# A change to a kernel

A Trainium2 kernel in Tile. Each change is traced through the code before it is run; then its result is given, and at the end why.

## The inputs

From the reference program:

~~~python
D_MODEL = 2048
BATCH = 1
SEQ = 256
DEPTH = 2
CHUNK = 128
NORM_EPS = 1e-6
RET_HEADS = 4
RET_HEAD_DIM = 128
RET_WIDTH = RET_HEADS * RET_HEAD_DIM
RET_GN_EPS = 1e-6
ROPE_BASE = 10000.0
SSM_HEADS = 16
SSM_HEAD_DIM = 64
SSM_WIDTH = SSM_HEADS * SSM_HEAD_DIM
SSM_GROUPS = 2
SSM_STATE = 128
SSM_CONV = 4
SSM_CONV_DIM = SSM_WIDTH + 2 * SSM_GROUPS * SSM_STATE
SSM_NORM_EPS = 1e-5
RWKV_HEADS = 8
RWKV_HEAD_DIM = 64
RWKV_WIDTH = RWKV_HEADS * RWKV_HEAD_DIM
RWKV_DECAY_RANK = 96
RWKV_AAA_RANK = 96
RWKV_MV_RANK = 64
RWKV_GATE_RANK = 256
RWKV_LN_EPS = 64e-5
D_MIX = RET_WIDTH + SSM_WIDTH + RWKV_WIDTH
RET_COLS = 4 * RET_WIDTH
SSM_COLS = SSM_WIDTH + SSM_CONV_DIM + SSM_HEADS
RWKV_COLS = 3 * RWKV_WIDTH + RWKV_DECAY_RANK + RWKV_AAA_RANK + RWKV_GATE_RANK
SSM_OFF = RET_COLS
RWKV_OFF = RET_COLS + SSM_COLS
IN_COLS = RET_COLS + SSM_COLS + RWKV_COLS
D_FF = ((8 * D_MODEL + 3 * 256 - 1) // (3 * 256)) * 256
~~~

The reference program's inputs, by name, type and shape:

~~~text
x: float32 [1, 256, 2048]
norm_mix_w: float32 [2, 2048]
w_in_first: float32 [2048, 6608]
w_in_rest: float32 [1, 2048, 6672]
ssm_conv_w: float32 [2, 4, 1536]
ssm_conv_b: float32 [2, 1536]
ssm_dt_bias: float32 [2, 16]
ssm_a_log: float32 [2, 16]
ssm_d: float32 [2, 16]
ssm_norm_w: float32 [2, 1024]
rwkv_mu: float32 [2, 1984]
rwkv_mu_v: float32 [1, 64]
rwkv_w0: float32 [2, 512]
rwkv_w2: float32 [2, 96, 512]
rwkv_a0: float32 [2, 512]
rwkv_a2: float32 [2, 96, 512]
rwkv_v0: float32 [1, 512]
rwkv_v2: float32 [1, 64, 512]
rwkv_g2: float32 [2, 256, 512]
rwkv_k_k: float32 [2, 512]
rwkv_k_a: float32 [2, 512]
rwkv_r_k: float32 [2, 8, 64]
rwkv_ln_w: float32 [2, 512]
rwkv_ln_b: float32 [2, 512]
w_out: float32 [2, 2048, 2048]
norm_ffn_w: float32 [2, 2048]
ffn_w_gate: float32 [2, 2048, 5632]
ffn_w_up: float32 [2, 2048, 5632]
ffn_w_down: float32 [2, 5632, 2048]
final_norm_w: float32 [2048]
~~~

## The kernel

This version passes the check below. Parts that the changes do not touch are left out, as marked.

~~~python
import math
import numpy as np
import concourse.bass as bass
from concourse import mybir
F32 = mybir.dt.float32
F32R = mybir.dt.float32r
AF = mybir.ActivationFunctionType
ALU = mybir.AluOpType
PSUM = bass.MemoryType.PSUM
P = 128
D = 2048
SEQ = 256
DEPTH = 2
D_FF = 5632
NORM_EPS = 1e-6
SSM_EPS = 1e-5
RET_EPS = 1e-6
RWKV_EPS = 64e-5
EXP_HALF = math.exp(-0.5)
FFN_PARTS = [6, 5]
SEVEN = (2, 4, 5)
DOWN_SEVEN = (2, 5, 8, 14, 17, 19)
IN_ORDER = ["rs", "rk", "rr", "rv", "bc", "x0", "x1", "z0", "z1", "z2", "q", "k", "v", "g"]
OUT_ORDER = [0, 1, 2, 3]
IN_CM = {"rs", "rk", "rr", "rv", "bc", "x0", "x1"}
IN_W = {n: 512 for n in IN_ORDER}
IN_W.update(z0=360, z1=340, z2=340)
PP = {}
_off = 0
for _n, _w in (("nmw", 16), ("nfw", 16), ("cw", 48), ("cb", 12), ("mu", 16), ("w0", 4), ("a0", 4),
               ("kk", 4), ("ka", 4), ("rk", 4), ("lnw", 4), ("lnb", 4), ("v0", 4), ("snw", 8),
               ("dtb", 16), ("alog", 16), ("dsk", 16)):
    PP[_n] = (_off, _off + _w)
    _off += _w
NPP = _off
CC = {}
_off = 0
for _n, _w in (("ident", 128), ("mrw", 128), ("triu", 128), ("tril", 128), ("cos", 128),
               ("sin", 128), ("nsin", 128), ("ind8", 32), ("indt", 512), ("bones", 128)):
    CC[_n] = (_off, _off + _w)
    _off += _w
NCC = _off
class Trunk:
    def __init__(self, tc, A, ctx):
        self.tc, self.nc, self.A = tc, tc.nc, A
        ep = ctx.enter_context
        self.cp = ep(tc.tile_pool(name="cp", bufs=1))
        self.rp = ep(tc.tile_pool(name="rp", bufs=1))
        self.wp = ep(tc.tile_pool(name="wp", bufs=3))
        self.xp = ep(tc.tile_pool(name="xp", bufs=4))
        self.up = ep(tc.tile_pool(name="up", bufs=22))
        self.sp = ep(tc.tile_pool(name="sp", bufs=2))
        self.dp = ep(tc.tile_pool(name="dp", bufs=4, space=PSUM))
        self.mp = ep(tc.tile_pool(name="mp", bufs=4, space=PSUM))
        self.n = 0
        self.load = {"dve": 0.0, "act": 0.0, "pool": 0.0, "pe": 0.0}
        self.bg = {}
        self.delay = {}
        self.turn = 0
    def nm(self, s):
        self.n += 1
        return f"{s}_{self.n}"
    def U(self, dt=F32):
        t = self.up.tile([P, 1088], dt, tag="u", name=self.nm("u"))
        return t[:, :1040]
    def S(self, n, p=P):
        t = self.sp.tile([p, n], F32, tag=f"s{n}", name=self.nm("s"), bufs=4 if n in (8, 32, 256) else 1 if n > 256 else 2)
        return t
    def PS(self):
        t = self.mp.tile([P, 512], F32, tag="mx", name=self.nm("mx"))
        return t
    @staticmethod
    def _free(ap):
        r = 1
        for s in ap.shape[1:]:
            r *= s
        return r
    def tt(self, out, a, b, op, eng=None):
        if eng is None:
            self.load["dve"] += 0.06 + self._free(out) / 960.0
            self.nc.vector.tensor_tensor(out, a, b, op=op)
        else:
            self.load["pool"] += 0.1 + self._free(out) / 450.0
            self.nc.gpsimd.tensor_tensor(out, a, b, op=op)
    def ts(self, out, a, s1, op0, s2=None, op1=None):
        self.load["dve"] += 0.06 + self._free(out) / 960.0
        if op1 is None:
            self.nc.vector.tensor_scalar(out, a, s1, None, op0=op0)
        else:
            self.nc.vector.tensor_scalar(out, a, s1, s2, op0=op0, op1=op1)
    def stt(self, out, a, s, b, op0, op1):
        self.load["dve"] += 0.06 + self._free(out) / 960.0
        self.nc.vector.scalar_tensor_tensor(out, in0=a, scalar=s, in1=b, op0=op0, op1=op1)
    def act(self, out, in_, func, **kw):
        self.load["act"] += 0.2 + self._free(out) / 1400.0
        self.nc.scalar.activation(out, in_, func, **kw)
    def rec(self, out, in_):
        self.load["dve"] += 0.06 + self._free(out) / 120.0
        self.nc.vector.reciprocal(out, in_)
    def mm(self, out, lhsT, rhs, start=True, stop=True):
        self.load["pe"] += 4 * max(64, self._free(rhs)) / 2400.0
        self.nc.tensor.matmul(out, lhsT=lhsT, rhs=rhs, start=start, stop=stop)
    def tr(self, out, in_, ident):
        self.load["pe"] += max(64, self._free(ident)) / 2400.0
        self.nc.tensor.transpose(out, in_, ident)
    def cst(self, name, p=P):
        a, b = CC[name]
        return self.cc[:p, a:b]
    def par(self, l, name, i=None):
        a, b = PP[name]
        if i is None:
            return self.pp[l][:, a:b]
        return self.pp[l][:, a + i:a + i + 1]
    def queue(self, lane, gen):
        self.bg.setdefault(lane, []).append(gen)
        self.delay.setdefault(lane, 0)
    def step(self, lane):
        tasks = self.bg[lane]
        while tasks:
            try:
                self.delay[lane] = next(tasks[0]) or self.DEF.get(lane, 0)
                return True
            except StopIteration:
                tasks.pop(0)
        return False
    def pump(self):
        before = dict(self.load)
        spent = lambda: any(self.load[k] - before[k] >= c for k, c in self.CREDIT.items())
        lanes = [x for x in self.bg if self.bg[x]]
        for x in lanes:
            self.delay[x] -= 1
        self.turn += 1
        k = self.turn % max(len(lanes), 1)
        for x in lanes[k:] + lanes[:k]:
            while self.delay[x] <= 0 and self.step(x):
                if spent():
                    return
    def round(self):
        for x in self.bg:
            self.step(x)
    def setup(self):
        nc, A = self.nc, self.A
        self.plan()
        self.late = []
        self.pp = [self.cp.tile([P, NPP], F32, tag=f"pp{l}", name=f"pp{l}") for l in range(DEPTH)]
        self.cc = self.cp.tile([P, NCC], F32, tag="cc", name="cc")
        self.ident = self.cst("ident")
        self.negh = self.cp.tile([P, 32], F32, tag="negh", name="negh")[:, :16]
        nc.vector.memset(self.negh, -0.5)
        nc.scalar.dma_start(self.pp[0], A["pp"][0])
        one = self.U(mybir.dt.bfloat16)
        nc.vector.memset(one[:, :512], 1.0)
        ps = self.PS()
        for i in range(11):
            nc.tensor.matmul(ps, lhsT=one[:, :P], rhs=one[:, :512], start=i == 0, stop=i == 10)
        warm = self.S(1)
        self.act(warm, self.negh[:, 0:1], AF.Sigmoid)
        xt = []
        for g in range(4):
            t = self.U()
            xt.append(self.v4(t))
            for h in range(2):
                nc.sync.dma_start(t[:, h * 512:h * 512 + 512], A["xt"][g][:, h * 512:h * 512 + 512])
                self.fetch(min(2 * g + h + 1, self.RAW))
        self.xt = []
        for g in range(4):
            xh = self.xp.tile([P, 4, 256], F32R, tag="xh", name=self.nm("xh"))
            xl = self.xp.tile([P, 4, 256], F32R, tag="xl", name=self.nm("xl"))
            for k in range(4):
                w = self.par(0, "nmw", g * 4 + k)
                self.act(xh[:, k, :], xt[g][:, k, :], AF.Copy, scale=w)
                self.stt(xl[:, k, :], xt[g][:, k, :], w, xh[:, k, :].bitcast(F32), ALU.mult, ALU.subtract)
                if k % 2:
                    self.split(min(2 * g + k // 2 + 1, self.SPLIT))
            self.xt.append((xh, xl))
        nc.sync.dma_start(self.cc, A["cst"])
        self.ones = self.cp.tile([P, P], F32, tag="ones", name="ones")
        nc.gpsimd.memset(self.ones, 1.0)
        self.triu_r = self.cp.tile([P, P], F32R, tag="triur", name="triur")
        self.bones_r = self.cp.tile([P, P], F32R, tag="bonesr", name="bonesr")
        self.vf = self.cp.tile([P, 1040], F32, tag="vf", name="vf")
        self.sq = None
        self.res = [self.rp.tile([P, 2, 512], F32, tag=f"res{g}", name=f"res{g}") for g in range(4)]
        self.queue("x", self.first_squares(xt))
    def first_squares(self, xt):
        nc, A = self.nc, self.A
        for g in range(4):
            yield 2
            t = xt[g].rearrange("p a b -> p (a b)")
            self.act(t, t, AF.Square)
            if g:
                self.tt(self.sq, self.sq, t, ALU.add, eng="pool")
            else:
                self.sq = t
        for n in (512, 256):
            self.tt(self.sq[:, :n], self.sq[:, :n], self.sq[:, n:2 * n], ALU.add, eng="pool")
        self.small_weights(0)
        nc.gpsimd.tensor_copy(self.triu_r, self.cst("triu"))
        nc.gpsimd.tensor_copy(self.bones_r, self.cst("bones"))
        yield 16
        nc.sync.dma_start(self.pp[1], A["pp"][1])
        for g in range(4):
            yield 4
            nc.sync.dma_start(self.res[g], A["x"][g])
    def small_weights(self, l):
        nc, A = self.nc, self.A
        self.wa, self.g2 = self.U()[:, :1024], self.U()[:, :1024]
        nc.gpsimd.dma_start(self.wa[:, 0:512], A["rw2"][l])
        nc.gpsimd.dma_start(self.wa[:, 512:1024], A["ra2"][l])
        nc.gpsimd.dma_start(self.g2.rearrange("p (k c) -> p k c", k=2), A["rg2"][l])
    RAW, SPLIT = 5, 3
    def plan(self):
        seq, parts, done = [], [], []
        def plain(tiles, kind="n"):
            for t in tiles:
                parts.append((kind, len(seq)))
                seq.append(t)
                done.append(len(seq))
        def pairs(w, first, kps, seven):
            for kp in kps:
                t = [(w, (first + 2 * kp + j) * P * 1024, 512) for j in range(2)]
                if kp in seven:
                    parts.extend((f"s{j}", len(seq)) for j in range(3))
                    seq.extend(t)
                    done.extend([len(seq)] * 3)
                else:
                    plain(t, "c")
        for l in range(DEPTH):
            off = 0
            for n in (IN_W[name] for name in IN_ORDER):
                plain((f"win{l}", off + kp * 2 * P * n, n) for kp in range(8))
                off += D * n
            for g in range(4):
                plain(("wout", (l * 4 + g) * D * 512 + kp * 2 * P * 512, 512) for kp in range(8))
            f0 = 0
            for nf in FFN_PARTS:
                for f in range(f0, f0 + nf):
                    pairs("wgu", (l * 11 + f) * 16, range(8), SEVEN)
                lastp = f0 + nf == 11
                for g2 in range(2):
                    if lastp and l + 1 == DEPTH and g2:
                        for g in range(2):
                            plain(("wdown", g * 2 * nf * 2 * P * 512 + kp * 2 * P * 512, 512) for kp in range(2 * nf))
                    else:
                        pairs("wdp", (l * 2 + g2) * 44, range(2 * f0, 2 * (f0 + nf)), DOWN_SEVEN)
                f0 += nf
        self.seq, self.parts, self.done = seq, parts, done
        self.loaded, self.cast, self.used = [], [], 0
    @staticmethod
    def cuts(i, n):
        return [slice(0, n), slice(n, 2 * n)] if i == 0 else [slice(0, 2 * n)]
    def fetch(self, upto):
        while len(self.loaded) < min(upto, len(self.seq)):
            w, off, n = self.seq[len(self.loaded)]
            raw = self.wp.tile([P, 1024], F32, tag="raw", name=self.nm("raw"), bufs=self.RAW)
            src = self.A[w][off:off + 2 * P * n].rearrange("(p f) -> p f", p=P)
            for c in self.cuts(len(self.loaded), n):
                self.nc.sync.dma_start(raw[:, c], src[:, c])
            self.loaded.append(raw)
    def split(self, upto):
        nc = self.nc
        def halve(raw, cuts):
            wh = self.wp.tile([P, 1024], F32R, tag="wh", name=self.nm("wh"), bufs=self.SPLIT)
            wl = self.wp.tile([P, 1024], F32R, tag="wl", name=self.nm("wl"), bufs=self.SPLIT)
            for c in cuts:
                nc.scalar.activation(wh[:, c], raw[:, c], AF.Copy)
                nc.vector.tensor_tensor(wl[:, c], raw[:, c], wh[:, c].bitcast(F32), op=ALU.subtract)
            return wh, wl
        while len(self.cast) < min(upto, len(self.parts)):
            p = len(self.cast)
            kind, i = self.parts[p]
            raw = self.loaded[i]
            if kind == "n" and i >= len(self.seq) - 2 * FFN_PARTS[-1]:
                wh, wl = self.U(F32R), self.U(F32R)
                nc.scalar.activation(wh[:, :1024], raw, AF.Copy)
                nc.vector.tensor_tensor(wl[:, :1024], raw, wh[:, :1024].bitcast(F32), op=ALU.subtract)
                self.cast.append((wh, wl))
            elif kind == "n":
                self.cast.append(halve(raw, self.cuts(i, self.seq[i][2])))
            elif kind == "c":
                self.cast.append(halve(raw, [slice(0, 1024)]))
            elif kind == "s0":
                r1 = self.loaded[i + 1]
                u1, u2 = self.U(), self.U()
                h = lambda t, j: t[:, j * 512:(j + 1) * 512]
                v = lambda t: t[:, :1024].rearrange("p (a c) -> p a c", a=2)
                nc.vector.tensor_tensor(v(u1), v(raw), h(r1, 1).rearrange("p (o c) -> p o c", o=1).to_broadcast([P, 2, 512]),
                                        op=ALU.add)
                nc.vector.tensor_tensor(h(u2, 0), h(u1, 0), h(raw, 1), op=ALU.add)
                nc.vector.tensor_tensor(h(u2, 1), h(u2, 0), h(r1, 0), op=ALU.add)
                wh, wl = halve(raw, [slice(0, 1024)])
                b = self.U(F32R)
                nc.scalar.activation(h(b, 0), h(r1, 0), AF.Copy)
                nc.vector.tensor_tensor(h(b, 1), h(r1, 0), h(b, 0).bitcast(F32), op=ALU.subtract)
                self.cast.append((wh, wl, b))
                self.sums = (u1, u2)
                self.loaded[i + 1] = None
            else:
                self.cast.append(halve(self.sums[int(kind[1]) - 1][:, :1024], [slice(0, 1024)]))
            self.loaded[i] = None
    def wtile(self, kinds=("n",)):
        p = self.used
        assert self.parts[p][0] in kinds, (self.parts[p], kinds)
        upto = min(p + self.SPLIT - 1, len(self.parts))
        self.fetch(self.done[upto - 1])
        if len(self.cast):
            self.fetch(self.done[len(self.cast) - 1] + self.RAW)
        self.split(upto)
        self.fetch(self.done[upto - 1] + self.RAW)
        r = self.cast[p]
        self.cast[p] = None
        self.used += 1
        return r
    def dps(self):
        t = self.dp.tile([P, 512], F32, tag="dn", name=self.nm("dn"))
        return t
    CREDIT = {"dve": 0.35, "act": 0.9, "pool": 0.8, "pe": 0.8}
    DEF = {"ssm": 2, "ret": 2}
# ... lines 319 to 331 left out
                        o = ps[m // 2][:, (m % 2) * 256:(m % 2) * 256 + 256]
                        nc.tensor.matmul(o, lhsT=wh[:, c], rhs=xh, start=st and m % 2 == 0, stop=False)
                        nc.tensor.matmul(o, lhsT=wh[:, c], rhs=xl, start=False, stop=False)
                        nc.tensor.matmul(o, lhsT=wl[:, c], rhs=xh, start=False, stop=sp and m % 2 == 1)
                else:
                    c = slice(j * n, (j + 1) * n)
                    for t in range(2):
                        o = ps[t][:, :n]
                        x = slice(t * P, (t + 1) * P)
                        nc.tensor.matmul(o, lhsT=xh[:, x], rhs=wh[:, c], start=st, stop=False)
                        nc.tensor.matmul(o, lhsT=xl[:, x], rhs=wh[:, c], start=False, stop=False)
                        nc.tensor.matmul(o, lhsT=xh[:, x], rhs=wl[:, c], start=False, stop=sp)
                self.pump()
            self.flush()
        return ps
    def flush(self):
        for f in self.late:
            f()
        self.late = []
    def new_x(self):
        self.ssq = self.S(8)
        self.xt = []
        self.comb = {}
    def post_x(self, l, g, wname):
        xh = self.xp.tile([P, 4, 256], F32R, tag="xh", name=self.nm("xh"))
        xl = self.xp.tile([P, 4, 256], F32R, tag="xl", name=self.nm("xl"))
        src = lambda t, k: self.res[g][:, t, k * P:(k + 1) * P]
        scale = lambda k: self.par(l, wname, g * 4 + k)
        if wname == "nfw":
            for b in range(2):
                self.post_pair(2 * g + b, lambda t, k: src(t, 2 * b + k), lambda k: scale(2 * b + k),
                               xh[:, 2 * b:2 * b + 2, :], xl[:, 2 * b:2 * b + 2, :])
        else:
            self.transpose_split(src, xh, xl, scale)
        self.xt.append((xh, xl))
        self.squares(g)
    def post_pair(self, kp, src, scale, xh, xl):
        fl = lambda t: t.rearrange("p a b -> p (a b)")
        ps = self.PS()
        for k in range(2):
            for t in range(2):
                self.tr(ps[:, k * 256 + t * P:k * 256 + (t + 1) * P], src(t, k), self.ident)
        w = self.U()
        for k in range(2):
            self.act(w[:, k * 256:(k + 1) * 256], ps[:, k * 256:(k + 1) * 256], AF.Copy, scale=scale(k))
        self.act(fl(xh), w[:, :512], AF.Copy)
        self.tt(fl(xl), w[:, :512], fl(xh).bitcast(F32), ALU.subtract)
        if kp in SEVEN:
            self.comb[kp] = self.block_sums(w, "pool")
    def block_sums(self, w, eng):
        eng = None if eng == "dve" else eng
        a11, a21, a12, a22, s1, s2, s3, q = [w[:, i * P:(i + 1) * P] for i in range(8)]
        self.tt(s1, a21, a22, ALU.subtract, eng=eng)
        self.tt(s2, s1, a11, ALU.subtract, eng=eng)
        self.tt(s3, a11, a21, ALU.subtract, eng=eng)
        self.tt(q, a12, s2, ALU.add, eng=eng)
        c = self.U(F32R)
        self.act(c[:, 0:512], w[:, 512:1024], AF.Copy)
        self.tt(c[:, 512:1024], w[:, 512:1024], c[:, 0:512].bitcast(F32), ALU.subtract)
        return c
    def squares(self, g):
        sq = self.U()
        for t in range(2):
            self.act(sq[:, t * 512:(t + 1) * 512], self.res[g][:, t, :], AF.Square,
                     accum_out=self.ssq[:, t * 4 + g:t * 4 + g + 1])
    def transpose_split(self, src, xh, xl, scale):
        for b in range(2):
            ps = self.PS()
            for k in range(2):
                for t in range(2):
                    self.tr(ps[:, k * 256 + t * P:k * 256 + (t + 1) * P], src(t, 2 * b + k), self.ident)
            if scale is None:
                o = xh[:, 2 * b:2 * b + 2, :].rearrange("p a b -> p (a b)")
                self.act(o, ps, AF.Copy)
                self.tt(xl[:, 2 * b:2 * b + 2, :].rearrange("p a b -> p (a b)"), ps, o.bitcast(F32), ALU.subtract)
            else:
                for k in range(2):
                    s = scale(2 * b + k)
                    pk = ps[:, k * 256:(k + 1) * 256]
                    self.act(xh[:, 2 * b + k, :], pk, AF.Copy, scale=s)
                    self.stt(xl[:, 2 * b + k, :], pk, s, xh[:, 2 * b + k, :].bitcast(F32), ALU.mult, ALU.subtract)
    def rsqrt(self, out, in_, n, scale, eps):
        self.ts(out, in_, scale, ALU.mult, eps, ALU.add)
        self.tt(out, out, self.negh[:, :n], ALU.pow, eng="pool")
    def finish_x(self):
        nc = self.nc
        s2 = self.S(2)
        if self.sq is not None:
            ps = self.PS()
            for t in range(2):
                self.mm(ps[:, t:t + 1], self.sq[:, t * P:(t + 1) * P], self.ones[:, 0:1])
            self.ts(s2, ps[:, 0:2], 1.0, ALU.mult)
            self.sq = None
        else:
            nc.vector.tensor_reduce(s2, self.ssq.rearrange("p (t g) -> p t g", t=2), axis=mybir.AxisListType.X, op=ALU.add)
        self.rstd = self.S(3)
        self.rsqrt(self.rstd[:, 0:2], s2, 2, 1.0 / D, NORM_EPS)
    def begin(self, l, ps):
        self.finish_x()
        yield 2
        dg = self.S(256)
        for t in range(2):
            self.ts(dg[:, t * P:(t + 1) * P], self.ident, self.rstd[:, t:t + 1], ALU.mult)
        yield 1
        pb = self.PS()
        self.mm(pb[:, :256], self.ones, dg)
        self.rbc = self.U()[:, :257]
        self.act(self.rbc[:, :256], pb[:, :256], AF.Copy)
        yield from self.rwkv_small(l, self.evac_cm(ps, 1))
    def xs(self, k):
        h, lo = self.xt[k // 4]
        return h[:, k % 4, :], lo[:, k % 4, :]
    def evac_cm(self, ps, pad):
        t = self.U()
        v = t[:, :4 * (256 + pad)].rearrange("p (m c) -> p m c", m=4)
        self.nc.gpsimd.memset(v[:, :, 0:pad], 0.0)
        rb = self.rbc[:, 0:256].rearrange("p (o c) -> p o c", o=1).to_broadcast([P, 2, 256])
        for b in range(2):
            self.tt(v[:, 2 * b:2 * b + 2, pad:], ps[b].rearrange("p (m c) -> p m c", m=2), rb, ALU.mult)
        return v
    def v4(self, t):
        return t[:, :1024].rearrange("p (m c) -> p m c", m=4)
    def mix(self, l, pv, mi, out=None):
        d = self.v4(self.U())
        self.tt(d, pv[:, :, 0:256], pv[:, :, 1:257], ALU.subtract)
        yield
        s = self.v4(self.U() if out is None else out)
        for m in range(4):
            self.stt(s[:, m, :], d[:, m, :], self.par(l, "mu", mi + m), pv[:, m, 1:257], ALU.mult, ALU.add)
        yield
        return s
    def mm3(self, out, lhsT, rhs, start=True, stop=True):
        (lh, ll), (rh, rl) = lhsT, rhs
        parts = [(lh, rh)] + ([(lh, rl)] if rl is not None else []) + ([(ll, rh)] if ll is not None else [])
        for i, (x, y) in enumerate(parts):
            self.load["pe"] += self._free(y) / 2400.0
            self.nc.tensor.matmul(out, lhsT=x, rhs=y, start=start and i == 0, stop=stop and i == len(parts) - 1)
    def halves(self, src, n=1024):
        h, lo = self.U(F32R), self.U(F32R)
        self.act(h[:, :n], src, AF.Copy)
        self.tt(lo[:, :n], src, h[:, :n].bitcast(F32), ALU.subtract)
        return h, lo
    def lowrank(self, terms, fn):
        for b in range(2):
            ps = self.PS()
            for m in range(2):
                ct = 2 * b + m
                o = ps[:, m * 256:(m + 1) * 256]
                for i, (w, c, x, k, p) in enumerate(terms):
                    self.mm3(o, [h[p, c + ct * P:c + (ct + 1) * P] for h in w], [h[p, k * 256:(k + 1) * 256] for h in x],
                             start=i == 0, stop=i == len(terms) - 1)
            for m in range(2):
                fn(2 * b + m, ps[:, m * 256:(m + 1) * 256])
            yield
    def rwkv_small(self, l, pv):
        R = self.R = {}
        nc = self.nc
        wa = self.halves(self.wa)
        yield
        s = yield from self.mix(l, pv, 0)
        self.act(s[:96, 0, :], s[:96, 0, :], AF.Tanh)
        self.act(s[:, 2:4, :], s[:, 2:4, :], AF.Sigmoid)
        yield
        x = self.halves(s.rearrange("p m c -> p (m c)"))
        yield 2
        g2 = self.halves(self.g2)
        sg = self.U()
        sgv = sg.rearrange("p (a b) -> p a b", b=65)
        nc.gpsimd.memset(sgv[:, :, 0:1], 0.0)
        lo, hi, al = slice(0, 96), slice(96, 128), slice(0, 128)
        yield
        def fz(ct, o):
            self.act(sgv[:, ct * 4:ct * 4 + 4, 1:65], o.rearrange("p (a b) -> p a b", b=64), AF.Sigmoid,
                     bias=self.par(l, "w0", ct))
        yield from self.lowrank([(wa, 0, x, 0, lo)], fz)
        a = R["a"] = self.v4(self.U())
        def fa(ct, o):
            self.act(a[:, ct, :], o, AF.Sigmoid, bias=self.par(l, "a0", ct))
        yield from self.lowrank([(wa, 512, x, 1, lo)], fa)
        if l > 0:
            sv = R["sv"] = self.v4(self.U())
            def fv(ct, o):
                self.act(sv[:, ct, :], o, AF.Sigmoid, bias=self.par(l, "v0", ct))
            yield from self.lowrank([(wa, 0, x, 0, hi), (wa, 512, x, 1, hi)], fv)
        g = R["g"] = self.v4(self.U())
        def fg(ct, o):
            self.act(g[:, ct, :], o, AF.Copy)
        yield from self.lowrank([(g2, 0, x, 2, al), (g2, 512, x, 3, al)], fg)
        S = self.U()
        self.load["dve"] += 1.2
        d0 = self.U()
        nc.gpsimd.memset(d0, 1.0)
        nc.gpsimd.memset(d0.rearrange("p (a b) -> p a b", b=65)[:, :, 0:1], 0.0)
        nc.vector.tensor_tensor_scan(S, d0, sg, 0.0, ALU.mult, ALU.add)
        yield
        Sv = S.rearrange("p (a b) -> p a b", b=65)
        Sv4 = S.rearrange("p (c k b) -> p c k b", c=4, k=4)
        f = self.S(12)
        fv_ = f.rearrange("p (c k) -> p c k", c=4)
        self.tt(fv_, Sv4[:, :, 0:3, 64], Sv4[:, :, 0:3, 32], ALU.subtract)
        self.tt(fv_, fv_, Sv4[:, :, 1:4, 32], ALU.add)
# ... lines 533 to 543 left out
    def rwkv_k(self, l, pv):
# ... lines 545 to 589 left out
        AR = R["AR"] = [self.U()[:, :1024].rearrange("p (a s b) -> p a s b", a=8, s=2) for _ in range(2)]
        KB = R["KB"] = [self.U()[:, :1024].rearrange("p (a s b) -> p a s b", a=8, s=2) for _ in range(2)]
# ... lines 592 to 602 left out
        KT = R["KT"] = []
# ... lines 604 to 617 left out
    def rwkv_r(self, l, pv):
        R, nc = self.R, self.nc
        r = yield from self.mix(l, pv, 8)
        AR, KB = R["AR"], R["KB"]
# ... lines 622 to 625 left out
        AM = R["AM"] = []
# ... lines 627 to 666 left out
        bo = R["bo"] = self.v4(self.U())
        rh = self.halves(r.rearrange("p m c -> p (m c)"))
        yield 2
        for b in range(2):
            ps = self.PS()
            self.mm3(ps, (self.bones_r, None), [h[:, b * 512:(b + 1) * 512] for h in rh])
            self.act(bo[:, 2 * b:2 * b + 2, :].rearrange("p a b -> p (a b)"), ps, AF.Copy)
        yield
    def rwkv_inv(self, st):
        R, nc = self.R, self.nc
        d1, d2 = self.scr
        yield 3
        nc.sync.dma_start(d1, st.rearrange("p a b -> p (a b)"))
        F = self.U()
        Fv = F[:, :1024].rearrange("p (s t) -> p s t", s=32)
        for q in range(4):
            for e in range(2):
                nc.sync.dma_start(Fv[64 * e + 16 * q:64 * e + 16 * q + 16],
                                    d1[32 * q:32 * q + 32].rearrange("s (c t) -> c s t", t=32))
        X = self.U()
        Xv = X[:, :512].rearrange("p (j t) -> p j t", j=16)
        nc.gpsimd.memset(X[:, :512], 0.0)
        for e in range(2):
            nc.gpsimd.memset(X[64 * e:64 * e + 64, e:512:34], 1.0)
        T = self.U()
        yield 3
        for s in range(31):
            n, w = s // 2 + 1, 31 - s
            tv = T[:, :n * w].rearrange("p (j t) -> p j t", j=n)
            self.tt(tv, Xv[:, 0:n, s:s + 1].to_broadcast([P, n, w]),
                    Fv[:, s:s + 1, s + 1:32].to_broadcast([P, n, w]), ALU.mult)
            self.tt(Xv[:, 0:n, s + 1:32], Xv[:, 0:n, s + 1:32], tv, ALU.add)
            if s % 2:
                yield 1
        yield 4
        d2v = d2.rearrange("c (i e t) -> e c i t", e=2, t=32)
        for e in range(2):
            nc.sync.dma_start(d2v[e], Xv[64 * e:64 * e + 64])
        xt = []
        for i in range(2):
            t = self.U()
            nc.gpsimd.memset(t[:, :1024], 0.0)
            xt.append(t[:, :1024].rearrange("p (a b) -> p a b", b=P))
            for q in range(4):
                p = slice(32 * q, 32 * q + 32)
                nc.sync.dma_start(xt[i][p, :, p],
                                  d2[16 * q + 8 * i:16 * q + 8 * i + 8].rearrange("c (s t) -> s c t", t=32))
        yield 6
        R["XT"] = xt
        yield
    def rwkv_v(self, l, pv):
        R, nc = self.R, self.nc
        v = yield from self.mix(l, pv, 12, self.vf if l == 0 else None)
        if l > 0:
            d = self.v4(self.U())
            self.tt(d, self.v4(self.vf), v, ALU.subtract, eng="pool")
            yield
            self.tt(d, d, R["sv"], ALU.mult)
            yield
            self.tt(v, v, d, ALU.add)
            yield
        bo = R["bo"]
        self.tt(bo, bo, v, ALU.mult)
        yield
        VU = []
        for i in range(2):
            vu = self.U()[:, :1024].rearrange("p (c h d) -> p c h d", c=2, h=8)
            ps = self.PS()
            for hh in range(2):
                p = slice(64 * hh, 64 * hh + 64)
                for c in range(2):
                    for a in range(4):
                        tk = (2 * i + c) * 64
                        (self.mm if hh else self.tr)(ps[p, (c * 4 + a) * 64:(c * 4 + a) * 64 + 64],
                                                     v[p, a, tk:tk + 64], self.ident[p, p])
            for hh in range(2):
                p = slice(64 * hh, 64 * hh + 64)
                for c in range(2):
                    self.act(vu[p, c].rearrange("p (a h) d -> p a h d", h=2)[:, :, hh, :],
                             ps[p, c * 256:(c + 1) * 256].rearrange("p (a d) -> p a d", d=64), AF.Copy)
            VU += [vu[:, 0], vu[:, 1]]
            yield
        while "XT" not in R:
            yield 1
        yt = self.U()
        ytv = yt[:, :1024].rearrange("p (t a h d) -> p t a h d", t=2, a=4, h=2)
        AR, AM, XT, KT, f = R["AR"], R["AM"], R["XT"], R["KT"], R["f"]
        hp = [slice(0, 64), slice(64, 128)]
        S0 = None
        for c in range(4):
            vu = VU[c]
            vh = vu.rearrange("p (a h) d -> p a h d", h=2)
            ps = self.PS()
            for a in range(4):
                q = (a % 2) * 4 + c
                for hh in range(2):
                    o = ps[hp[1 - hh], a * 64:a * 64 + 64]
                    self.mm(o, AM[c][hp[hh], 2 * a + hh, 0:64], vh[hp[hh], a, hh, :], start=True, stop=c == 0)
                    if c > 0:
                        self.mm(o, AR[a // 2][hp[hh], q, 0, :], S0[hp[hh], a * 64:a * 64 + 64], start=False, stop=True)
            p1 = self.S(256)
            self.act(p1, ps[:, 0:256], AF.Copy)
            yield
            X, L = XT[c // 2], R["LB"][c // 2]
            ca = (c % 2) * 4
            ps = self.PS()
            for a in range(4):
                self.mm(ps[:, a * 64:a * 64 + 64], X[:, ca + a, :], p1[:, a * 64:a * 64 + 64])
            u = self.S(256)
            self.act(u, ps[:, 0:256], AF.Copy)
            yield
            ps = self.PS()
            for a in range(4):
                self.mm(ps[:, a * 64:a * 64 + 64], L[:, ca + a, :], u[:, a * 64:a * 64 + 64])
            self.act(p1, ps[:, 0:256], AF.Copy)
            yield
            ps = self.PS()
            for a in range(4):
                self.mm(ps[:, a * 64:a * 64 + 64], X[:, ca + a, :], p1[:, a * 64:a * 64 + 64])
            for hh in range(2):
                p = hp[1 - hh]
                self.tt(vh[p, :, hh, :], u[p].rearrange("p (a d) -> p a d", d=64),
                        ps[p, 0:256].rearrange("p (a d) -> p a d", d=64), ALU.add)
            yield
            if c < 3:
                ps = self.PS()
                for a in range(4):
                    for hh in range(2):
                        self.mm(ps[hp[hh], a * 64:a * 64 + 64], KT[c][:, 2 * a + hh, :], vh[:, a, hh, :])
                Sn = self.S(256)
                fb = f[:, :, c:c + 1].to_broadcast([P, 4, 64])
                pv_ = ps[:, 0:256].rearrange("p (a d) -> p a d", d=64)
                Sv = Sn.rearrange("p (a d) -> p a d", d=64)
                if c > 0:
                    self.tt(Sn, ps[:, 0:256], S0, ALU.add)
                    self.tt(Sv, Sv, fb, ALU.mult)
                else:
                    self.tt(Sv, pv_, fb, ALU.mult)
                yield
            rows = hp[c % 2]
            pss = [self.PS(), self.PS()]
            if c > 0:
                for hh in range(2):
                    for a in range(4):
                        q = (a % 2) * 4 + c
                        self.nc.tensor.matmul(pss[hh][rows, a * 64:a * 64 + 64], lhsT=AR[a // 2][hp[hh], q, 1, :],
                                              rhs=S0[hp[hh], a * 64:a * 64 + 64], start=a == 0, stop=False)
            for hh in range(2):
                for a in range(4):
                    self.mm(pss[hh][rows, a * 64:a * 64 + 64], AM[c][:, 2 * a + hh, 64:128], vh[:, a, hh, :],
                            start=c == 0 and a == 0, stop=a == 3)
            for hh in range(2):
                self.act(ytv[rows, c // 2, :, hh, :], pss[hh][rows, 0:256].rearrange("p (a d) -> p a d", d=64), AF.Copy)
            if c < 3:
                S0 = Sn
            yield
            if c % 2:
                t = c // 2
                st = self.S(48)
                mv = self.S(18)[:, :16]
                for h in range(8):
                    self.load["dve"] += 0.3
                    nc.vector.bn_stats(st[:, h * 6:(h + 1) * 6], yt[:, t * 512 + h * 64:t * 512 + (h + 1) * 64])
                    nc.vector.bn_aggr(mv[:, h * 2:(h + 1) * 2], st[:, h * 6:(h + 1) * 6])
                yield
                rs = self.S(9)
                self.rsqrt(rs[:, 0:8], mv.rearrange("p (h o) -> p h o", o=2)[:, :, 1], 8, 1.0, RWKV_EPS)
                yield 3
                for h in range(8):
                    o = yt[:, t * 512 + h * 64:t * 512 + (h + 1) * 64]
                    self.ts(o, o, mv[:, 2 * h:2 * h + 1], ALU.subtract, rs[:, h:h + 1], ALU.mult)
                yield 2
        y = self.v4(self.U())
        for b in range(2):
            ps = self.PS()
            for m in range(2):
                ct = 2 * b + m
                for t in range(2):
                    self.tr(ps[:, m * 256 + t * P:m * 256 + (t + 1) * P], yt[:, t * 512 + ct * P:t * 512 + (ct + 1) * P], self.ident)
            for m in range(2):
                ct = 2 * b + m
                self.act(y[:, ct, :], ps[:, m * 256:(m + 1) * 256], AF.Identity, scale=self.par(l, "lnw", ct),
                         bias=self.par(l, "lnb", ct))
            yield
        self.tt(y, y, bo, ALU.add)
        yield
        self.tt(y, y, R["g"], ALU.mult)
        yield
        yh = self.v4(self.U(F32R))
        self.act(yh, y, AF.Copy)
        yl = self.v4(self.U(F32R))
        self.tt(yl, y, yh.bitcast(F32), ALU.subtract)
        self.yt[0] = (yh, yl)
        self.R = None
        yield
    def conv(self, l, pv, mi):
        acc = self.v4(self.U())
        for m in range(4):
            w = lambda i: self.par(l, "cw", (mi + m) * 4 + i)
            self.act(acc[:, m, :], pv[:, m, 0:256], AF.Copy, scale=w(0))
            for i in range(1, 4):
                self.stt(acc[:, m, :], pv[:, m, i:i + 256], w(i), acc[:, m, :], ALU.mult, ALU.add)
            self.act(acc[:, m, :], acc[:, m, :], AF.Silu, bias=self.par(l, "cb", mi + m))
            yield
        return acc
    def ssm_bc(self, l, pv):
        M = self.M = {}
        acc = yield from self.conv(l, pv, 0)
        M["BC"] = acc
        yield 2
        ps = self.PS()
        for g in range(2):
            self.tr(ps[:, g * P:(g + 1) * P], acc[:, g, 0:P], self.ident)
        bt = M["Bt"] = self.U()[:, :258]
        self.act(bt[:, :256], ps[:, :256], AF.Copy)
        ps = self.PS()
        for c in range(2):
            for g in range(2):
                self.mm(ps[:, (c * 2 + g) * P:(c * 2 + g + 1) * P], acc[:, g, c * P:(c + 1) * P],
                        acc[:, 2 + g, c * P:(c + 1) * P])
        cb = M["cb"] = self.U()[:, :512]
        self.tt(cb.rearrange("p (a c) -> p a c", a=4), ps.rearrange("p (a c) -> p a c", a=4),
                self.cst("tril").rearrange("p (o c) -> p o c", o=1).to_broadcast([P, 4, P]), ALU.mult)
        yield
    def ssm_xs(self, l, pv, i):
        M = self.M
        acc = yield from self.conv(l, pv, 4 + 4 * i)
        if i == 0:
            M["x"] = [self.U(), self.U()]
        yield 3
        for t in range(2):
            ps = self.PS()
            for m in range(4):
                self.tr(ps[:, m * P:(m + 1) * P], acc[:, m, t * P:(t + 1) * P], self.ident)
            self.act(M["x"][t][:, i * 512:(i + 1) * 512], ps, AF.Copy)
            yield
    def ssm_dt(self, l, raw):
# ... lines 904 to 931 left out
        ah = self.sp.tile([P, 32], F32R, tag="ah", name=self.nm("ah"))
# ... lines 933 to 961 left out
        def masked(i):
            r = []
            for ap in (ah.bitcast(F32), al):
                m = self.U(F32R)
                for h in range(8):
                    self.act(m[:, h * P:(h + 1) * P], tl, AF.Copy, scale=ap[:, 8 * i + h:8 * i + h + 1])
                    if h % 4 == 3:
                        yield 1
                r.append(m)
            return r
# ... lines 972 to 1009 left out
    def ssm_out(self, l):
        M = self.M
# ... lines 1012 to 1036 left out
    def evac_tm(self, ps, n, func=None):
        t = self.U()
        for i in range(2):
            self.act(t[:, i * 512:i * 512 + n], ps[i][:, :n], func or AF.Copy, scale=self.rstd[:, i:i + 1])
        return t
    def ret_qk(self, x, name):
        T = self.T
# ... lines 1044 to 1106 left out
    def ret_out(self, g):
        y = self.T["y"]
        self.tt(y[:, :1024], y[:, :1024], g[:, :1024], ALU.mult)
        yh = self.v4(self.U(F32R))
        yl = self.v4(self.U(F32R))
        self.transpose_split(lambda t, k: y[:, t * 512 + k * P:t * 512 + (k + 1) * P], yh, yl, None)
        self.yt[3] = (yh, yl)
        self.T = None
        yield
# ... lines 1116 to 1151 left out
                    def fin(l=l):
                        self.M["z"] = zt
                        yield from self.ssm_out(l)
# ... lines 1155 to 1163 left out
    def add_res(self, g, ps):
        for t in range(2):
            r = self.res[g][:, t, :]
            self.tt(r, r, ps[t], ALU.add)
    def out_proj(self, l):
        self.new_x()
        def xs(k):
            i = OUT_ORDER[k // 4]
            while self.yt[i] is None:
                self.round()
            h, lo = self.yt[i]
            return h[:, k % 4, :], lo[:, k % 4, :]
# ... lines 1176 to 1181 left out
    def blocks(self, kps, xs, comb, mid):
        mm = self.nc.tensor.matmul
        def prod(o, x, w, start, stop):
            for i, (a, b) in enumerate(((0, 0), (1, 0), (0, 1))):
                mm(o, lhsT=x[a], rhs=w[b], start=start and i == 0, stop=stop and i == 2)
        C = [self.dps() for _ in range(4)]
        M = None
        blk = lambda w, j: tuple(t[:, j * 512:(j + 1) * 512] for t in w)
        seven = [kp for kp in kps if kp in comb]
        for kp in kps:
            xk = [xs(2 * kp + j) for j in range(2)]
            A = lambda t, k: tuple(h[:, t * P:(t + 1) * P] for h in xk[k])
# ... lines 1194 to 1199 left out
            else:
# ... lines 1201 to 1203 left out
                if first:
                    M = [self.PS() for _ in range(4)]
# ... lines 1206 to 1220 left out
    def sums_of(self, M, v, z, w, y):
        self.act(v, M[0], AF.Copy)
        self.tt(z, v, M[3], ALU.add)
        self.tt(w, M[1], z, ALU.subtract)
        self.tt(y, M[2], z, ALU.add)
    def gate_up(self, f, rstd):
# ... lines 1227 to 1229 left out
        def mid(M):
            self.sums_of(M, v, z, w_, y)
        C, M = self.blocks(range(8), self.xs, self.comb, mid)
# ... lines 1233 to 1242 left out
        def finish(t):
            ps = self.PS()
            for k in range(4):
                self.tr(ps[:, k * P:(k + 1) * P], sg[:, t * 512 + k * P:t * 512 + (k + 1) * P], self.ident)
            o, p4 = hh[:, :, t * P:(t + 1) * P], ps.rearrange("p (k c) -> p k c", k=4)
            self.act(o, p4, AF.Copy)
            self.tt(hl[:, :, t * P:(t + 1) * P], p4, o.bitcast(F32), ALU.subtract)
            for b in need:
                self.act(need[b][:, 0:512].rearrange("p (k s c) -> p k s c", k=2, s=2)[:, :, t, :],
                         p4[:, 2 * b:2 * b + 2, :], AF.Copy)
                if t:
                    self.hcomb[2 * f + b] = self.block_sums(need[b], "dve")
# ... lines 1255 to 1264 left out
            def xs(k):
                h, lo = hts[(k - 4 * f0) // 4]
                return h[:, k % 4, :], lo[:, k % 4, :]
# ... lines 1268 to 1286 left out
    def down(self, g2, kps, xs):
# ... lines 1288 to 1290 left out
        def mid(M):
            self.sums_of(M, v, z, w, y)
            self.tt(r[0], r[0], v, ALU.add)
            self.tt(v, M[1], y, ALU.subtract)
            for a, b in ((1, w), (2, y), (3, v)):
                self.tt(r[a], r[a], b, ALU.add)
        C, _ = self.blocks(kps, xs, self.hcomb, mid)
        for a in range(4):
            self.tt(r[a], r[a], C[a], ALU.add)
    def last_group(self, g, fw):
        self.squares(g)
        for t in range(2):
            r = self.res[g][:, t, :]
            self.tt(r, r, fw(g), ALU.mult)
    def final_weight(self):
        fw = [self.U(), self.U()]
        src = self.A["fnw"]
        for i in range(2):
            self.nc.gpsimd.dma_start(fw[i][:, :1024], src[:, i * 1024:(i + 1) * 1024].to_broadcast([P, 1024]))
        return lambda g: fw[g // 2][:, (g % 2) * 512:(g % 2) * 512 + 512]
# ... lines 1311 to 1347 left out
    def run(self):
        self.setup()
        d1 = self.nc.dram_tensor("rw_scr1", [P, 512], F32, kind="Internal").ap()
        d2 = self.nc.dram_tensor("rw_scr2", [64, 1024], F32, kind="Internal").ap()
        self.scr = (d1, d2)
        for l in range(DEPTH):
            if l:
                self.small_weights(l)
            self.in_proj(l)
            self.out_proj(l)
            self.ffn(l)
def _rows(v, n):
    return np.asarray(v, dtype=np.float32).reshape(n, P).T
def _constants():
    c = np.zeros((P, NCC), np.float32)
    def put(name, a):
        s, e = CC[name]
        c[:a.shape[0], s:e] = a.reshape(a.shape[0], e - s)
# ... lines 1366 to 1384 left out
def _ret_mask():
    j, q = np.arange(P)[:, None], np.arange(256)[None, :]
    rm = np.zeros((P, 4, 256))
    for h in range(4):
        lg = np.log1p(-np.exp2(-5.0 - h))
        rm[:, h] = np.where(q >= j, np.exp(np.maximum(q - j, 0) * lg), 0.0) * 128.0 ** -0.5
    return rm.astype(np.float32).reshape(P, 1024)
def _tiles(w, n):
    k = w.shape[0] // (2 * P)
    return np.ascontiguousarray(w.reshape(k, 2, P, n).transpose(0, 2, 1, 3)).reshape(-1)
def _pairs(a, b, seven):
    k = a.shape[0] // (2 * P)
    w = np.stack([a.reshape(k, 2, P, 512), b.reshape(k, 2, P, 512)], axis=2).transpose(0, 1, 3, 2, 4)
    o = np.empty((k, 2, P, 2, 512), w.dtype)
    for kp in range(k):
        if kp in seven:
            o[kp, 0, :, 0], o[kp, 0, :, 1], o[kp, 1, :, 0], o[kp, 1, :, 1] = \
                w[kp, 0, :, 0], w[kp, 1, :, 1], w[kp, 1, :, 0], w[kp, 0, :, 1]
        else:
            o[kp] = w[kp]
    return o.reshape(-1)
def _layout(i):
# ... lines 1407 to 1426 left out
        def put(name, a):
            s, e = PP[name]
            pp[:, s:e] = a
# ... lines 1430 to 1458 left out
    wo, gu, dp, down = [], [], [], []
    for l in range(DEPTH):
# ... lines 1461 to 1463 left out
        wo += [_tiles(w[:, g * 512:(g + 1) * 512], 512) for g in range(4)]
        gu += [_pairs(i["ffn_w_gate"][l][:, g * 512:(g + 1) * 512], i["ffn_w_up"][l][:, g * 512:(g + 1) * 512], SEVEN)
               for g in range(11)]
        d = [i["ffn_w_down"][l][:, g * 512:(g + 1) * 512] for g in range(4)]
# ... lines 1468 to 1472 left out
def build(nc, arrays):
    from contextlib import ExitStack
    import concourse.tile as tile
    A = {n: nc.dram_tensor(n, a.shape, mybir.dt.from_np(a.dtype), kind="ExternalInput").ap() for n, a in arrays.items()}
    A["out"] = nc.dram_tensor("out", [4, P, 2, 512], F32, kind="ExternalOutput").ap()
    with tile.TileContext(nc) as tc, ExitStack() as ctx:
        Trunk(tc, A, ctx).run()
def kernel(**inputs):
    import concourse.bacc as bacc
    from concourse.bass_utils import run_bass_kernel_spmd
    arrays = _layout(inputs)
    nc = bacc.Bacc("TRN2", target_bir_lowering=False, num_devices=1)
    build(nc, arrays)
    r = run_bass_kernel_spmd(nc, [arrays], core_ids=[0])
    y = r.results[0]["out"]
    return np.ascontiguousarray(y.transpose(2, 1, 0, 3)).reshape(1, SEQ, D)
~~~

## The check

Each version is built for the chip and then run in the instruction-level simulator with its race detector on. The run must end, and the outputs must be finite and agree with the reference within bounds. A version can fail by a data race, a semaphore race, a deadlock, NaN or inf, wrong values, a read of memory that it has not written, or a refusal by the build. The simulator fills memory that was never written with NaN and refuses most reads of bytes that still belong to an earlier tile. Tile gives a tile its slot at its first write; tiles of one tag take their slots in the order in which the code first writes them, while other ready work may be reordered; a deadlock over slots is found when the kernel is built. The race detector takes semaphore waits and drains, with what follows from them, as order. Queue order serves between TensorE's matmuls and transposes, except in the row-tile case below; on another engine it does not order a compute instruction's write after an earlier compute instruction's read, whatever the distance. It also counts as data races, when nothing orders them, two engines on one PSUM bank and 32-partition quadrant, reads included; two matmuls from different row tiles of one tiling mode into one bank and quadrant; and two Pool instructions in which different Q7 cores both read or both write the same 16 partitions, the cores being counted from each operand's start partition. A wait on an engine's compute instruction covers its earlier compute instructions. Most reads of SBUF or PSUM bytes last written under another tensor's name are refused, padding included.

## Change 1, to the kernel above

~~~diff
--- before.py
+++ after.py
@@ -208,7 +208,7 @@
         nc.gpsimd.dma_start(self.wa[:, 0:512], A["rw2"][l])
         nc.gpsimd.dma_start(self.wa[:, 512:1024], A["ra2"][l])
         nc.gpsimd.dma_start(self.g2.rearrange("p (k c) -> p k c", k=2), A["rg2"][l])
-    RAW, SPLIT = 5, 3
+    RAW, SPLIT = 6, 3
     def plan(self):
         seq, parts, done = [], [], []
         def plain(tiles, kind="n"):
@@ -429,7 +429,7 @@
     def begin(self, l, ps):
         self.finish_x()
         yield 2
-        dg = self.S(256)
+        dg = self.U()[:, :256]
         for t in range(2):
             self.ts(dg[:, t * P:(t + 1) * P], self.ident, self.rstd[:, t:t + 1], ALU.mult)
         yield 1
@@ -764,7 +764,7 @@
                     self.mm(o, AM[c][hp[hh], 2 * a + hh, 0:64], vh[hp[hh], a, hh, :], start=True, stop=c == 0)
                     if c > 0:
                         self.mm(o, AR[a // 2][hp[hh], q, 0, :], S0[hp[hh], a * 64:a * 64 + 64], start=False, stop=True)
-            p1 = self.S(256)
+            p1 = self.U()[:, :256]
             self.act(p1, ps[:, 0:256], AF.Copy)
             yield
             X, L = XT[c // 2], R["LB"][c // 2]
@@ -772,7 +772,7 @@
             ps = self.PS()
             for a in range(4):
                 self.mm(ps[:, a * 64:a * 64 + 64], X[:, ca + a, :], p1[:, a * 64:a * 64 + 64])
-            u = self.S(256)
+            u = self.U()[:, :256]
             self.act(u, ps[:, 0:256], AF.Copy)
             yield
             ps = self.PS()
@@ -793,7 +793,7 @@
                 for a in range(4):
                     for hh in range(2):
                         self.mm(ps[hp[hh], a * 64:a * 64 + 64], KT[c][:, 2 * a + hh, :], vh[:, a, hh, :])
-                Sn = self.S(256)
+                Sn = self.U()[:, :256]
                 fb = f[:, :, c:c + 1].to_broadcast([P, 4, 64])
                 pv_ = ps[:, 0:256].rearrange("p (a d) -> p a d", d=64)
                 Sv = Sn.rearrange("p (a d) -> p a d", d=64)
~~~

### Trace

1. The hunks, in order.
   - `RAW, SPLIT = 6, 3`: tag `raw` in `wp` goes from 5 to 6 slots, and the prefetch distance in `setup` and `wtile` follows.
   - `begin`: `dg` moves from tag `s256` (4 slots of 1024 B) to tag `u` (22 slots of 4352 B).
   - `rwkv_v`: `p1`, `u` and `Sn` make the same move, once per chunk `c`; `Sn` only for `c < 3`.
   - No PSUM tag, shape or engine changes.

2. Does the sixth raw slot keep its order? In `setup`, `fetch(min(2*g+h+1, RAW))` loads 1, 2, … 6, then stays at 6 with nothing cast: six tiles, six slots. In `wtile`, `fetch(done[len(cast)-1] + RAW)` leads the consumed raws by at most 6. A seven-product pair counts both raws as done at `s0`, which reads both `raw` and `r1`. At the end, `min(upto, len(self.seq))` stops the loads. This place is sound.

3. Space. `raw` grows by 4096 B and the four printed `S(256)` sites disappear, freeing 4 × 1024 B.
   - cp: 2×800 (784 padded to a multiple of 32) + 6272 + 128 + 3×512 + 4160 = 13696
   - rp: 16384
   - wp: 6×4096 + 6×4096 = 49152
   - xp: 32768
   - up: 22×4352 = 95744

   These sum to 207744 B. The Trainium skill's SBUF page gives about 208 KiB usable, so about 5,100 B remain for the other `sp` tags, as before. Whether an omitted line still calls `S(256)` is not visible.

4. Bytes and names. `dg[:, :256]` is written in two halves before `mm(pb[:, :256], self.ones, dg)`. `p1` and `u` are fully written by `act(…, ps[:, 0:256])`; both `hp[1 - hh]` halves and all four `a` fill that PSUM range. `Sn` is written by a `tt` over all 256 columns before `S0 = Sn`. Nothing reads columns 256 and up, and the dtype is F32 throughout. No unwritten read follows.

5. What does tag `u` hold when chunk 0 starts? By printed lines:
   - `AR` 2
   - `AM` 4, inferred: `AM[c][:, 2*a+hh, 64:128]` spans 8×128 = 1024 columns for each c
   - `LB` 2, indexed `c // 2` with 8×128 columns
   - `XT` 2
   - VU 2
   - `yt`, `bo`, `R["g"]` 3
   - `rbc` 1, still needed by later `evac_cm` calls
   - `KT` at least 2: 512 columns for each of three chunks

   That is about 18 of 22. How `KT`, `AM` and `LB` are allocated is left out, so this is an estimate from indexing.

6. Does the state space branch overlap? `rwkv_v` spins at `while "XT" not in R`, and `rwkv_inv` yields 3, 3, fifteen 1s, 4 and 6, at least 31 pumps. Meanwhile the order moves from `rv` to `bc`, `x0`, `x1`. `ssm_bc` keeps `acc` as `M["BC"]`, then `bt` and `cb`; `ssm_xs` adds `pv`, another `acc`, and two `M["x"]` tiles. Lane queuing sits in partly omitted `in_proj`, so the exact interleave is unseen, yet `pump` serves all lanes in turn.

7. Middle trip, c = 1. `AM[0]` is spent, so about 17 long tiles remain. Adding `BC`, `bt`, `cb`, one `pv` and one `acc` reaches 22, exactly the pool. After the change, `S0`, `p1`, `u` and `Sn` add up to four more: about 26 wanted.

8. Is excess demand only a delay? Tiles of one tag take slots in code order. If an `acc` or `pv` of the ssm lane comes before `p1` in code and waits for a slot, the next slot can be one that only `rwkv_v` frees, such as `XT[0]`, `LB[0]` or VU's first tile after chunk 1. Formerly `p1` came from `s256` and the chain could go on past that blocked tile. Now `p1` queues behind it, while the release that it needs comes after `p1`. That is a cycle.

9. Last trip, c = 3: no `Sn`, and `AM[0..2]`, `XT[0]` and `LB[0]` are gone, so pressure falls by then. `dg` in `begin` comes early, before most of `R` exists, with few tiles live. Neither is the tight place; chunks 0 to 2 are.

10. Weighing. Raw prefetch, bytes and space trade evenly on the printed lines. The remaining risk is slot exhaustion of `u`, which now ties the RWKV recurrence to the ssm lane's allocations. The forecast is a slot deadlock found at build; the omitted allocations leave room for a pass.

Verdict before the run: it deadlocks (chance of passing: 33 in 100).

### Result

The version deadlocked.

~~~text
DeadlockException: Deadlock detected!
Tile u_309_2442 (needed by I-2443, InstActivation from kernel.py::96) is waiting for a slot of tag 'u' of pool 'up' (bufs=22); all of that tag's slots are held by u_145_1084, u_146_1085, u_164_1224, u_172_1267, u_184_1350, u_190_1397, u_196_1444, u_205_1497, u_211_1544, u_212_1546, u_216_1602, u_234_1727, u_239_1767, u_253_1905, u_279_2187, u_281_2194, u_285_2226, u_289_2281, u_290_2287, u_307_2423, u_66_517, u_97_722.
Tile dn_367_2812 (needed by I-2820, InstMatmult from kernel.py::341) is waiting for a slot of tag 'dn' of pool 'dp' (bufs=4); all of that tag's slots are held by dn_273_2162, dn_274_2163, dn_319_2508, dn_320_2509.
Tile wh_384_2906 (needed by I-2908, InstActivation from kernel.py::266) is waiting for a slot of tag 'wh' of pool 'wp' (bufs=3); all of that tag's slots are held by wh_360_2773, wh_369_2814, wh_377_2864.
Tile raw_386_2910 (needed by I-2911, InstDMACopy from kernel.py::258) is waiting for a slot of tag 'raw' of pool 'wp' (bufs=6); all of that tag's slots are held by raw_347_2671, raw_352_2714, raw_358_2753, raw_362_2777, raw_371_2818, raw_379_2868.
If the tiles on a line above must be live at the same time, raise bufs= for their tag or give some of them another tag.
  line 1485, in kernel: build(nc, arrays)
  line 1478, in build: with tile.TileContext(nc) as tc, ExitStack() as ctx:
~~~

## Trying a fix

Steps 7 and 8 found this: `u_309_2442`, awaited by the InstActivation I-2443, finds all 22 `u` slots held; the `dn`, `wh` and `raw` waits likely follow. `p1`, `u` and `Sn` need separate storage, paid for by the unused columns 1040 to 1087 of each `U` tile.

~~~diff
--- before.py
+++ after.py
@@ -62,5 +62,5 @@
         return f"{s}_{self.n}"
     def U(self, dt=F32):
-        t = self.up.tile([P, 1088], dt, tag="u", name=self.nm("u"))
+        t = self.up.tile([P, 1040], dt, tag="u", name=self.nm("u"))
         return t[:, :1040]
     def S(self, n, p=P):
@@ -765,5 +765,5 @@
                     if c > 0:
                         self.mm(o, AR[a // 2][hp[hh], q, 0, :], S0[hp[hh], a * 64:a * 64 + 64], start=False, stop=True)
-            p1 = self.U()[:, :256]
+            p1 = self.S(256)
             self.act(p1, ps[:, 0:256], AF.Copy)
             yield
@@ -773,5 +773,5 @@
             for a in range(4):
                 self.mm(ps[:, a * 64:a * 64 + 64], X[:, ca + a, :], p1[:, a * 64:a * 64 + 64])
-            u = self.U()[:, :256]
+            u = self.S(256)
             self.act(u, ps[:, 0:256], AF.Copy)
             yield
@@ -794,5 +794,5 @@
                     for hh in range(2):
                         self.mm(ps[hp[hh], a * 64:a * 64 + 64], KT[c][:, 2 * a + hh, :], vh[:, a, hh, :])
-                Sn = self.U()[:, :256]
+                Sn = self.S(256)
                 fb = f[:, :, c:c + 1].to_broadcast([P, 4, 64])
                 pv_ = ps[:, 0:256].rearrange("p (a d) -> p a d", d=64)
~~~

The recurrence leaves tag `u`, while `RAW = 6` and the move of `dg` stay; `dg` dies before `rbc` takes a slot. Four `s256` slots hold `S0`, `p1`, `u` and `Sn`. Against the passing kernel, raw adds 4096 B and 22 × 192 B = 4224 B is saved, so space fits. `U` returns only 1040 columns, so no printed access loses bytes. What remains is a left-out direct use of pool `up`, or an effect of the deeper prefetch; both look unlikely. Chance of passing: 90 in 100.

The patched version passed the check.

The run confirms that the patched set builds and passes the check; it was not run on a chip. The patch cures the fault for the check. It keeps `RAW = 6` and the move of `dg`, and gives up the move of `p1`, `u` and `Sn`. No run tested the narrower `[P, 1040]` tile alone, so its need is arithmetic: 4224 B saved against 4096 B. That no left-out line uses pool `up` directly was a guess.

## Why change 1 failed

By the check's text, tiles of one tag take their slots in the order in which the code first writes them. A wait for a slot is therefore only a delay while some holder can be released by work that neither needs the waiting tile nor is held behind it, through data or through the order of slots. Within one chunk `p1` cannot be released before `u` is written, because `self.act(p1, ps[:, 0:256], AF.Copy)` rewrites it after a matmul has read `u`. Before the change the separate tag of `self.S(256)` protected these lines: its four slots are enough for `S0`, `p1`, `u` and `Sn`, of which at most three are live at once.

On a chip. The build stops while the instructions are being ordered, so no program exists and nothing reaches a chip.

The trace in hindsight. The outcome was reached by the right cause: steps 5 to 8 counted `u` and followed slot order to a cycle. Two items are false. Step 5 counts `yt` among the tiles held when chunk 0 starts, but a tile takes its slot at its first write, and `yt` is first written at the end of chunk 0. The list in step 5 adds up to 18, of which 17 can be held at that point. By c = 1 `yt` is held and `AM[0]` is spent, so step 7's 17 plus 5 is 22. Step 7's four more is one too many: `Sn` is first written from matmuls that read `vh` after the `tt` that is the last to read `u`, and `p1` was last read before that `tt`. At most `S0`, `p1` and `u` are live together, which makes about 25 wanted, not 26, and still more than 22. The 207744 B in step 3 and the 31 pumps in step 6, as a lower bound, also hold.

The place may differ. Step 7 stood at c = 1 and step 8 supposed an ssm `acc` or `pv` blocking `p1`; the numbering of the names suggests chunk 0, with `p1` holding a slot and `u` waiting, but the message names neither.

Steps 5 and 6 rested on left-out allocations (`KT`, `AM`, `LB`) and unseen lane queuing in `in_proj`. The result settles that the pool was full; the holders remain unidentified. The patched version passed with `dg` in tag `u` and `RAW = 6`, which agrees with steps 2 and 9 on those two hunks.

To carry over. When scratch tiles of a serial chain move to a pool tag that also holds the chain's long-lived inputs, count the live tiles at the tightest chunk, other lanes included, and ask whether any holder can be released before the new tile is written.
